# A change to a kernel

A Trainium2 kernel in raw Bass. Each change is traced through the code before it is run; then its result is given, and at the end why.

## The inputs

From the reference program:

~~~python
D_MODEL = 1024
BATCH = 1
SEQ = 512
DEPTH = 1
CTX_LEN = 256
GRID_W = 64
RET_W = D_MODEL // 2
RET_HEADS = 4
RET_HEAD_DIM = RET_W // RET_HEADS
FOURIER_W = D_MODEL - RET_W
FOURIER_GROUPS = 4
FOURIER_GROUP_DIM = FOURIER_W // FOURIER_GROUPS
MIX_W = RET_W + FOURIER_W
IN_W = 4 * RET_W + FOURIER_W
D_FF = ((8 * D_MODEL // 3 + 127) // 128) * 128
CONV_WIDTH = 3
CHUNK = 128
ROPE_BASE = 10000.0
NORM_EPS = 1e-6
N_MOD = 6
CONV_WIDTH_2 = D_MODEL // 2
CONV_KERNEL = 31
N_HEADS = 8
HEAD_DIM = 64
ATT_WIDTH = N_HEADS * HEAD_DIM
N_BRANCH = 2
D_FF_2 = -(-8 * D_MODEL // (3 * 256)) * 256
IN_COLS = 2 * CONV_WIDTH_2 + 3 * ATT_WIDTH + N_BRANCH * D_MODEL
Q_BLOCK = 128
EPS = 1e-6
_drawn_inputs = setup_inputs
def setup_inputs(seed=0):
    out = dict(first_inputs(seed))
    for name, value in second_inputs(seed + 1).items():
        if name != "x":
            out[name + "_2"] = value
    return out
def setup_inputs(seed=0):
    import zlib
    import numpy as np
    out = dict(_drawn_inputs(seed))
    spreads = {}
    factors = {'conv_b': 5.012,
     'pre_mix_g_2': 5.974,
     'post_mix_g_2': 6.766,
     'pre_ffn_g_2': 16.84,
     'post_ffn_g_2': 29.122,
     'conv_b_2': 8.0,
     'conv_ln_g_2': 29.369,
     'conv_ln_b_2': 28.141}
    for name, (base, spread) in spreads.items():
        noise = np.random.default_rng([zlib.crc32(name.encode()), seed]).standard_normal(out[name].shape)
        drawn = base * np.exp(spread * noise) if base else spread * noise
        out[name] = __import__('jax').numpy.asarray(drawn.astype(out[name].dtype))
    for name, factor in factors.items():
        out[name] = (out[name] * factor).astype(out[name].dtype)
    return out
~~~

## The kernel

This version passes the check below. Parts that the changes do not touch are left out, as marked.

~~~python
from contextlib import ExitStack
import numpy as np
import concourse.bass as bass
from concourse import mybir
P = 128
D, L, LC = 1024, 512, 256
KT = D // P
TT, TC = L // P, LC // P
HEADS, HD = 4, 128
RET = HEADS * HD
GROUPS = 4
FF = ((8 * D // 3 + 127) // 128) * 128
FT = FF // P
ROW = 64
NH2, HD2 = 8, 64
CW = 512
CT = CW // P
# ... lines 18 to 21 left out
C_KV, C_Q, C_F, C_DFT, C_G = 0, 4, 6, 8, 10
C_OUT = 12
C_UP = 16
C_DOWN = C_UP + FT
C_U = C_DOWN + 12
C_K2, C_V2, C_Q2, C_GATES = C_U + 4, C_U + 6, C_U + 8, C_U + 10
C_MERGE = C_GATES + 8
C_O = C_MERGE + 4
C_UP2 = C_O + 4
C_DOWN2 = C_UP2 + FT
# ... lines 32 to 38 stand in the diff
        ("cw2", TAPS * CT), ("cb2", CT), ("lng", CT), ("lnb", CT), ("dec", 2 * HEADS), ("mpos", 2 * TC)]
# ... lines 40 to 52 left out
SHIFT_AT, SCALE_AT, GATE_AT = {1: 8, 2: 32, 3: 56}, {1: 16, 2: 40, 3: 64}, {0: 0, 1: 24, 2: 48, 3: 72}
SP_AT = (0, P, 3 * P, 6 * P)
BAND = L + (TT - 1) * P
def build(nc, weights, ada, x_t, ctx_t, vecs, rope, band, pos, csd, masks, out):
    F, R = mybir.dt.float32, mybir.dt.float32r
    ALU, ACT = mybir.AluOpType, mybir.ActivationFunctionType
    mult, add, sub = ALU.mult, ALU.add, ALU.subtract
    stack = ExitStack()
    with stack:
        KB = 1024
        base = [(nc.sbuf_base + 31) // 32 * 32]
        def fix(name, shape, dt=F):
            size = int(np.prod(shape[1:])) * 4
            t = nc.alloc_sbuf_tensor_at(name, shape, dt, offset=base[0])
            base[0] += (size + 31) // 32 * 32
            return t
        def over(name, shape, at, dt=F):
            return nc.alloc_sbuf_tensor_at(name, shape, dt, offset=int(at))
        xT = fix("xT", [P, KT, L])
        H0 = base[0]
        hH, hL = fix("hH", [P, KT, L], R), fix("hL", [P, KT, L], R)
        raw = fix("raw", [P, 2, CH])
        WH, WL = fix("WH", [P, 2, CH], R), fix("WL", [P, 2, CH], R)
        ada_half = fix("ada_half", [P, 2, CH // 2])
        vec = fix("vec", [P, NV])
# ... lines 78 to 83 stand in the diff
        mod0 = fix("mod0", [P, 16, 2])
        mod = fix("mod", [P, 2 * ADA_LATER])
        gm = fix("gm", [P, 2, KT])
        gp = fix("gp", [P, KT])
        lg = fix("lg", [P, 3, 2 * HEADS])
        eps = fix("eps", [P, 1])
        ident2 = fix("ident2", [2, 2])
        zeta = fix("zeta", [P, 2, HEADS, TC])
        U = base[0]
# ... lines 93 to 97 left out
        tmp0 = over("tmp0", [P, 4, L], U + 32 * KB)
        kctmp = over("kctmp", [P, 2, 256], U + 40 * KB)
        sH, sL = over("sH", [P, 2, HEADS, P], U + 48 * KB, R), over("sL", [P, 2, HEADS, P], U + 52 * KB, R)
        hcH, hcL = over("hcH", [P, KT, LC], U + 56 * KB, R), over("hcL", [P, KT, LC], U + 64 * KB, R)
# ... lines 102 to 106 left out
        vcH, vcL = over("vcH", [P, TC, 256], U + 80 * KB, R), over("vcL", [P, TC, 256], U + 82 * KB, R)
        ropeT = over("ropeT", [P, 2, L], U + 84 * KB)
# ... lines 109 to 115 stand in the diff
        comb = over("comb", [P, L], U + 75.5 * KB)
        oT = over("oT", [P, HEADS, L], U + 77.5 * KB)
        fH, fL = over("fH", [P, GROUPS, L], U, R), over("fL", [P, GROUPS, L], U + 8 * KB, R)
# ... lines 119 to 121 left out
        tmp1 = over("tmp1", [P, 4, L], U)
# ... lines 123 to 134 left out
        spF = over("spF", [P, 2, L], H0 + 24 * KB)
# ... lines 136 to 142 stand in the diff
            def __getattr__(self, name):
# ... lines 144 to 150 left out
        def v(name, i, n=1):
            return vec[:, VAT[name] + i:VAT[name] + i + n]
        def step(n, of):
            return 1 if n < of - 1 else 17 - of
# ... lines 155 to 162 left out
            def link(self, ins):
                self.n += 1
                ins.then_inc(self.sem, 1)
                self.eng.wait_ge(self.sem, self.n if self.extra is None else self.extra + self.n)
# ... lines 167 to 172 left out
        def _(sp):
# ... lines 174 to 191 left out
            def load_chunk(c, slot):
                sp.wait_ge(s.lo_done, c - 1)
                sp.dma_start(raw[:, slot, :], weights[c]).then_inc(raw_in[slot], 16)
# ... lines 195 to 198 left out
            def load_job(a):
                for j in range(2):
                    load_half_job(a, j)
            job = 1
            for c in range(2, C_UP + 3):
# ... lines 204 to 227 stand in the diff
            sp.dma_start(mask_in[:, :, :], masks).then_inc(s.mask_in, 16)
            with sp.Fori((C_MERGE + 2) // 2, N_CHUNKS // 2) as i:
# ... lines 230 to 236 left out
        def _(pool):
# ... lines 238 to 240 left out
        def _(act):
            A = nc.scalar.activation
            own = Chain(act, s.act_own)
            def split_hi(c, slot, first=False):
                act.wait_ge(raw_in[slot], c * 8 + 16 - 8 * slot)
# ... lines 246 to 264 stand in the diff
                    act.wait_ge(s.csq_used, k - 1)
                A(scratch[:, k % 2, 0:LC], ctxT[:, k, :], ACT.Square).then_inc(s.csq_ready, 1)
            def squares_of_x(m):
                for k in range(KT):
# ... lines 269 to 271 left out
                            act.wait_ge(s.csq_used, KT)
# ... lines 273 to 286 stand in the diff
            act.wait_ge(s.lg_ready, 1)
            for d in range(2):
                for h in range(HEADS):
                    A(zeta[:, d, h, :], v("mpos", d * TC, TC), ACT.Exp,
                      scale=lg[:, 0, d * HEADS + h:d * HEADS + h + 1]).then_inc(s.zeta_exp, 1)
            act.wait_ge(s.csd_in, 16)
            A(csdH[:, :], csd_in[:, :], ACT.Copy).then_inc(s.csd_hi, 1)
            split_hi(0, 0, True)
            for q in range(4):
# ... lines 296 to 307 stand in the diff
                    act.wait_ge(summed, i - 1)
                A(tmp[0:64, i % 2, :], pb[64:128, :], ACT.Copy)
                A(tmp[64:128, i % 2, :], pb[0:64, :], ACT.Copy).then_inc(swapped, 1)
                act.wait_ge(summed, i + 1)
                A(dst[:, head, :], tmp[:, 2 + i % 2, :], ACT.Copy).then_inc(hi, 1)
# ... lines 313 to 316 left out
            for p in range(2):
# ... lines 318 to 332 left out
                act.wait_ge(s.mm_done, done(2 * p + 1, 2, 3))
                A(vcH[:, :, :], bank[2][:, :].rearrange("p (t e) -> p t e", t=2), ACT.Copy).then_inc(s.vc_hi, 1)
            for p in range(2):
                split_hi(C_Q + p + 1, 1 - p)
                for n in range(2):
# ... lines 338 to 367 stand in the diff
                    i = 2 * g + n
                    if g == GROUPS:
# ... lines 370 to 379 left out
            for p in range(2):
                split_hi(C_G + p + 1, 1 - p)
                for n in range(2):
                    i = 2 * p + n
                    act.wait_ge(s.mm_done, done(C_G + p, n, 2))
                    if i >= 2:
                        act.wait_ge(s.mix_lo, GROUPS + i - 1)
                    A(scratch[:, i % 2, :], bank[n][:, :], ACT.Silu).then_inc(s.g_silu, 1)
                    act.wait_ge(s.g_mul, i + 1)
# ... lines 389 to 411 stand in the diff
                            split_hi(c0 + 3 * p + j + 1, (3 * p + j + 1) % 2)
# ... lines 413 to 431 stand in the diff
            split_hi(C_UP + 1, 1)
            with act.Fori(0, FT // 2) as i:
                for j in range(2):
                    for x, tmp in enumerate((tA, tB)):
                        act.wait_ge(s.mm_done, 32 * i + done(C_UP + j, x, 2))
# ... lines 437 to 455 left out
            for c0, ready in ((C_K2, s.k2_hi), (C_V2, s.v2_hi), (C_Q2, s.q2_hi)):
                for i in range(4):
# ... lines 458 to 466 left out
                    else:
                        A(q2H[:, i, :], bank[i][:, :], ACT.Copy, scale=HD2 ** -0.5).then_inc(ready, 1)
            for p in range(8):
                split_hi(C_GATES + p + 1, (p + 1) % 2)
                for n in range(2):
# ... lines 472 to 478 stand in the diff
                w = P * (i % 4 + 1)
# ... lines 480 to 489 left out
            for i in range(4 * NH2 + 5):
# ... lines 491 to 500 left out
                if i >= 8 and i % 4 == 0:
# ... lines 502 to 504 left out
                    A(q2H[r:r + 64, h // 2, :], bank[4 + h % 2][r:r + 64, :], ACT.Copy).then_inc(s.o2_hi, 1)
            for k in range(CT):
                act.wait_ge(s.ln_center, k + 1)
                if k >= 2:
# ... lines 509 to 515 stand in the diff
                A(cH[:, k, :], cacc[:, k, :], ACT.Copy).then_inc(s.c_hi, 1)
# ... lines 517 to 533 left out
        def _(dve):
            V = nc.vector
            TT_, TS, STT = V.tensor_tensor, V.tensor_scalar, V.scalar_tensor_tensor
# ... lines 537 to 540 left out
            def ada_half_job(a, slot, half, c_col):
                dve.wait_ge(ada_in[half], 16 * a + 16)
                for k in range(4):
                    w = ada_half[:, half, 256 * k:256 * k + 256]
                    if half == k == 0:
                        ins = TS(ada_acc[:, slot, :], w, c_col(0), None, mult)
                    else:
                        ins = STT(ada_acc[:, slot, :], w, c_col(4 * half + k), ada_acc[:, slot, :], mult, add)
                    if k < 3:
                        own.link(ins)
                    else:
                        ins.then_inc(s.ada_read, 1)
                        dve.wait_ge(s.ada_read, 2 * a + (half + 1))
            def ada_job(a, slot, c_col, first=False):
                if not first:
                    dve.wait_ge(s.ada_summed, a - 1)
                for half in range(2):
                    ada_half_job(a, slot, half, c_col)
            ada_next = [0]
            def ada_now():
# ... lines 561 to 580 stand in the diff
            own.link(TS(lg[:, 0, :], dec, 0.0, None, ALU.min))
            dve.wait_ge(s.lg_ln, 1)
# ... lines 583 to 588 stand in the diff
            TT_(csdL[:, :], csd_in[:, :], csdH[:, :], sub).then_inc(s.csd_lo, 1)
            split_lo(0, 0)
            dve.wait_ge(s.mod0_done, 4)
            for j in range(2):
# ... lines 593 to 607 stand in the diff
                    dve.wait_ge(s.rope_in, 16)
# ... lines 609 to 647 left out
            for p in range(2):
# ... lines 649 to 652 left out
                if p == 0:
# ... lines 654 to 694 stand in the diff
                for n in range(2):
# ... lines 696 to 714 left out
            def post_gain(m):
                at = GATE_AT[m]
                own.link(TT_(gp[:, :], mod[:, at:at + KT], v(f"p{m}", 0, KT), mult))
# ... lines 718 to 727 stand in the diff
                if m == 3:
# ... lines 729 to 738 stand in the diff
                    split_lo(c0 + p + 1, (p + 1) % 2)
                    for _ in range(jobs):
# ... lines 741 to 744 left out
            def down_phase(m, c0, free0, skip):
                post_gain(m)
                for p in range(4):
                    for j in range(3):
# ... lines 749 to 769 stand in the diff
                for j in range(2):
# ... lines 771 to 779 left out
                    for x, (t, b, w) in enumerate(views):
                        STT(t[:, :, 0:ROW - 1], b[:, :, 1:ROW], vec[:, bass.ds(2 * i + w + 4 * FT, 1)],
                            t[:, :, 0:ROW - 1], mult, add).then_inc(s.bank_free, 1)
                    split_lo(2 * i + (C_UP + j + 2), j)
                    dve.wait_ge(s.bank_free, 4 * i + (B_UP + 2 * j + 2))
                    dve.wait_ge(s.ffn_silu, 2 * i + (j + 1))
# ... lines 786 to 801 stand in the diff
                    o = conv_n[0]
# ... lines 803 to 805 left out
                    shift, k = divmod(o, CT)
# ... lines 807 to 861 left out
            own.link(TS(rstd[:, :], bank[6][:, :], 1.0 / CW, None, mult))
# ... lines 863 to 869 stand in the diff
                dve.wait_ge(s.c_hi, k + 1)
                TT_(cL[:, k, :], cacc[:, k, :], cH[:, k, :], sub).then_inc(s.c_lo, 1)
# ... lines 872 to 896 left out
        def _(pe):
# ... lines 898 to 906 left out
            def project(o, slot, n, src_h, src_l, ks, start=True, stop=True, ready=None):
                for x, (kb, k) in enumerate(ks):
                    if ready is not None:
                        pe.wait_ge(ready[0], ready[1] + k + 1)
                    wh, wl = wblock(slot, kb, P * n, P * n + P)
                    ins = mm3(o, wh, wl, src_h[:, k, :], src_l[:, k, :], start and x == 0, stop and x == len(ks) - 1)
                return ins
            ALL = [(k, k) for k in range(KT)]
            ada_next = [0]
            def ada_sum(a, slot, col):
                pe.wait_ge(s.ada_read, 2 * a + 2)
                for j in range(2):
                    ins = mm(bank[7][:, col(j)], ada_acc[:, slot, P * j:P * j + P], ones[:, 0:1], start=True, stop=True,
                             skip_group_check=True)
                ins.then_inc(s.ada_summed, 1)
            def ada_now():
                a = ada_next[0] - 1
# ... lines 924 to 930 stand in the diff
                pe.wait_ge(ready, count)
                ins = mm(bank[b][:, 0:width], ones[:, :], src, start=(n == 0), stop=(n == of - 1))
                ins.then_inc(final if n == of - 1 and final is not None else done_s, 1)
# ... lines 934 to 1011 left out
            for p in range(2):
                have(C_Q + p)
                for n in range(2):
# ... lines 1015 to 1018 left out
                    project(bank[n][:, :], p, n, hH, hL, ALL).then_inc(s.mm_done, step(n, 2))
                if p == 0:
# ... lines 1021 to 1026 stand in the diff
                if i < TT * HEADS:
                    h, j = divmod(i, TT)
                    if i >= 2:
                        pe.wait_ge(s.a_mul, i - 1)
# ... lines 1031 to 1033 left out
                if i >= 2:
                    h, j = divmod(i - 2, TT)
                    pe.wait_ge(s.a_lo, i - 1)
                    if j == 0 and h >= 2:
                        pe.wait_ge(s.o_sum, h - 1)
# ... lines 1039 to 1049 stand in the diff
                    for d in range(2):
# ... lines 1051 to 1070 stand in the diff
                        for half in range(2):
                            ts = slice(P * (2 * n + half), P * (2 * n + half) + P)
# ... lines 1073 to 1091 left out
            for p in range(2):
                have(C_G + p)
                for n in range(2):
                    if p:
                        pe.wait_ge(s.g_silu, n + 1)
                    else:
# ... lines 1098 to 1107 stand in the diff
                    mm(bank[5][:, :], ones[:, :], scratch[:, k % 2, :], start=(k == 0), stop=(k == KT - 1))\
# ... lines 1109 to 1111 left out
            def out_phase(m, c0, free0, src_h, src_l, ready, jobs=0):
                for p in range(4):
                    have(c0 + p)
                    for n in range(2):
# ... lines 1116 to 1118 left out
                        else:
# ... lines 1120 to 1130 stand in the diff
                for p in range(4):
                    for j in range(3):
# ... lines 1133 to 1135 left out
                        for n in range(2):
# ... lines 1137 to 1139 left out
                            ins = project(bank[t % 4][:, :], c % 2, n, GH, GL, ks, j == 0, j == 2,
                                          ready=(ready, 0) if p == 0 and n == 0 else None)
                            if j == 2:
# ... lines 1143 to 1155 stand in the diff
            out_phase(0, C_OUT, B_OUT, mixH, mixL, None, 1)
            with pe.Fori(0, FT // 2) as i:
# ... lines 1158 to 1169 left out
            for i in range(4):
                have(C_U + i)
                for x in range(2):
# ... lines 1173 to 1178 stand in the diff
                    if n == 0:
# ... lines 1180 to 1269 left out
def col(i, width=P):
# ... lines 1271 to 1273 left out
    def put(c, w, cols, at=0):
# ... lines 1275 to 1332 left out
    decays = np.concatenate([np.asarray(ret_decay_fwd)[0], np.asarray(ret_decay_bwd)[0]])
# ... lines 1334 to 1352 left out
~~~

## The check

Each version is built for the chip and then run in the instruction-level simulator with its race detector on. The run must end, and the outputs must be finite and agree with the reference within bounds. A version can fail by a data race, a semaphore race, a deadlock, NaN or inf, wrong values, a read of memory that it has not written, or a refusal by the build. The simulator fills memory that was never written with NaN and refuses most reads of bytes that still belong to an earlier tile.

## Change 1, to the kernel above

~~~diff
--- before.py
+++ after.py
@@ -32,7 +32,7 @@
 N_CHUNKS = C_DOWN2 + 12
 ADA_FIRST = 8
 ADA_LATER = 40
-JOBS_UP = 18
+JOBS_UP = 14
 JOBS_DOWN = JOBS_UP + FT // 2
 VECS = [("c", KT), ("cc", KT), ("c2", KT), ("b_ada", 48), ("b_ada2", 48), ("g0", KT), ("p0", KT), ("g1", KT),
         ("p1", KT), ("g2", KT), ("p2", KT), ("g3", KT), ("p3", KT), ("cw", 3 * 2 * FT), ("cb", 2 * FT),
@@ -78,6 +78,7 @@
         ones = fix("ones", [P, P])
         csil = fix("csil", [P, KT, 2])
         csil2 = fix("csil2", [P, KT])
+        csil_up = fix("csil_up", [P, FT // 2, KT])
         rstd = fix("rstd", [P, L])
         scratch = fix("scratch", [P, 2, L])
         ada_acc = fix("ada_acc", [P, 2, 256])
@@ -109,7 +110,8 @@
         bandT = over("bandT", [P, BAND], U + 88 * KB)
         posT = over("posT", [P, L], U + 91.5 * KB)
         csdH, csdL = over("csdH", [P, 256], U + 93.5 * KB, R), over("csdL", [P, 256], U + 94.5 * KB, R)
-        decay = over("decay", [P, BAND], U + 56 * KB)
+        decay = (over("decay0", [P, BAND], U + 56 * KB), over("decay1", [P, BAND], U + 96 * KB))
+        sqacc = over("sqacc", [P, L], U + 99.5 * KB)
         xi = over("xi", [P, 2, L], U + 59.5 * KB)
         aF = over("aF", [P, 2, L], U + 63.5 * KB)
         aH, aL = over("aH", [P, 2, L], U + 67.5 * KB, R), over("aL", [P, 2, L], U + 71.5 * KB, R)
@@ -136,7 +138,7 @@
         atF = over("atF", [P, 2, L], H0 + 28 * KB)
         mask_in = over("mask_in", [P, 4, P], H0 + 28 * KB)
         cH, cL = over("cH", [P, CT, L], H0, R), over("cL", [P, CT, L], H0 + 8 * KB, R)
-        assert U + 96 * KB <= nc.sbuf_usable_end, (U, nc.sbuf_usable_end)
+        assert U + 101.5 * KB <= nc.sbuf_usable_end, (U, nc.sbuf_usable_end)
         bank = [stack.enter_context(nc.psum_tensor(f"bank{i}", [P, 512], F)) for i in range(8)]
         sems = {}
         class Sems:
@@ -204,24 +206,23 @@
                 load_chunk(c, c % 2)
                 if c == 2 or c - 2 in (C_DFT + 1, C_G):
                     continue
-                for _ in range(5 if c - 2 == C_F else 1):
-                    load_job(job)
-                    job += 1
-            assert job == 19, job
+                load_job(job)
+                job += 1
+            assert job == JOBS_UP + 1, job
             load_chunk(C_UP + 3, 1)
             with sp.Fori(0, FT // 2) as i:
                 for j in range(2):
                     load_chunk(2 * i + (C_UP + 4 + j), j)
                     load_half_job(i + JOBS_UP + 1, j)
             load_job(JOBS_DOWN + 1)
-            with sp.Fori(0, 4) as i:
+            with sp.Fori(0, 6) as i:
                 for j in range(2):
                     load_chunk(2 * i + (C_DOWN + 4 + j), j)
                     load_job(2 * i + (JOBS_DOWN + 2 + j))
-            load_chunk(C_DOWN + 12, 0)
+            load_chunk(C_DOWN + 16, 0)
             load_job(ADA_LATER - 1)
-            load_chunk(C_DOWN + 13, 1)
-            with sp.Fori((C_DOWN + 14) // 2, (C_MERGE + 2) // 2) as i:
+            load_chunk(C_DOWN + 17, 1)
+            with sp.Fori((C_DOWN + 18) // 2, (C_MERGE + 2) // 2) as i:
                 for j in range(2):
                     load_chunk(2 * i + j, j)
             sp.wait_ge(s.mm_done, 16 * C_MERGE)
@@ -246,19 +247,20 @@
                 if not first:
                     act.wait_ge(s.mm_done, 16 * c - 16)
                 A(WH[:, slot, :], raw[:, slot, :], ACT.Copy).then_inc(s.hi_done, 1)
-            def norm_hi(m, tmp, hi, width, mul_s, aff_s, done_s, shift, gain):
+            def norm_hi(m, tmp, hi, width, mul_s, done_s, shift):
                 for k in range(KT):
-                    t = tmp[:, k % 4, 0:width]
-                    if k % 2 == 0:
-                        act.wait_ge(mul_s, m * KT + k + 1)
-                        own.link(A(t, t, ACT.Identity, bias=shift(k), scale=gain(k)))
-                    else:
-                        act.wait_ge(aff_s, m * (KT // 2) + k // 2 + 1)
-                    A(hi[:, k, :], t, ACT.Copy).then_inc(done_s, 1)
+                    act.wait_ge(mul_s, m * KT + k + 1)
+                    A(hi[:, k, :], tmp[:, k % 4, 0:width], ACT.Identity, bias=shift(k)).then_inc(done_s, 1)
+            def inverse_root(to, mean_of, scale, ready):
+                own.link(A(to, mean_of, ACT.Ln, bias=eps[:, :], scale=scale))
+                A(to, to, ACT.Exp, scale=-0.5).then_inc(ready, 1)
+            def pin_ln_exp():
+                act.preload_act_table_set("natural_log_exp_and_others")
             act.wait_ge(s.vec_in, 16)
             A(csil[:, :, 0], v("c", 0, KT), ACT.Silu).then_inc(s.csil_ready, 1)
             A(csil[:, :, 1], v("cc", 0, KT), ACT.Silu).then_inc(s.csil_ready, 1)
             A(csil2[:, :], v("c2", 0, KT), ACT.Silu).then_inc(s.csil_ready, 1)
+            pin_ln_exp()
             act.wait_ge(s.ctx_in, 16)
             for k in range(KT):
                 if k >= 2:
@@ -273,14 +275,14 @@
                     else:
                         act.wait_ge(s.x_new, (m - 1) * KT + k + 1)
                         if k < 2:
-                            act.wait_ge(s.ysq_used, m * KT)
+                            act.wait_ge(s.ystat_done, m)
                     if k >= 2:
                         act.wait_ge(s.xsq_used, m * KT + k - 1)
                     A(scratch[:, k % 2, :], xT[:, k, :], ACT.Square).then_inc(s.xsq_ready, 1)
             squares_of_x(0)
             act.wait_ge(s.csq_used, KT)
             act.wait_ge(s.eps_ready, 1)
-            A(rstd[:, 0:LC], bank[6][:, 0:LC], ACT.Sqrt, bias=eps[:, :], scale=1.0 / D).then_inc(s.croot_ready, 1)
+            inverse_root(rstd[:, 0:LC], bank[6][:, 0:LC], 1.0 / D, s.croot_ready)
             act.wait_ge(s.lg_abs, 1)
             own.link(A(lg[:, 1, :], lg[:, 1, :], ACT.Exp))
             A(lg[:, 1, :], lg[:, 1, :], ACT.Ln, bias=1.0).then_inc(s.lg_ln, 1)
@@ -296,12 +298,11 @@
                 act.wait_ge(s.mod0_sum, 2 * q + 2)
                 A(m0row[:, 4 * P * q:4 * P * (q + 1)], bank[q][0:2, :], ACT.Copy).then_inc(s.mod0_row, 1)
             act.wait_ge(s.mod0_ready, 2)
-            norm_hi(0, tmp0, hcH, LC, s.cnorm_mul, s.cnorm_aff, s.hc_hi, lambda k: mod0[:, k, 1:2],
-                    lambda k: gm[:, 1, k:k + 1])
+            norm_hi(0, tmp0, hcH, LC, s.cnorm_mul, s.hc_hi, lambda k: mod0[:, k, 1:2])
             act.wait_ge(s.cnorm_mul, KT)
             act.wait_ge(s.xsq_used, KT)
-            A(rstd[:, :], bank[5][:, :], ACT.Sqrt, bias=eps[:, :], scale=1.0 / D).then_inc(s.xroot_ready, 1)
-            norm_hi(0, tmp0, hH, L, s.norm_mul, s.norm_aff, s.h_hi, lambda k: mod0[:, k, 0:1], lambda k: gm[:, 0, k:k + 1])
+            inverse_root(rstd[:, :], bank[5][:, :], 1.0 / D, s.xroot_ready)
+            norm_hi(0, tmp0, hH, L, s.norm_mul, s.h_hi, lambda k: mod0[:, k, 0:1])
             def rope_tile(i, tmp, pb, dst, head, done, swapped, summed, hi):
                 act.wait_ge(s.mm_done, done)
                 if i >= 2:
@@ -338,30 +339,49 @@
                     rope_tile(2 * p + n, qtmp, bank[n], qH, 2 * p + n, done(C_Q + p, n, 2), s.q_swap, s.q_sum, s.q_hi)
                 if p == 0:
                     states_hi(1)
-            for h in range(HEADS):
+            pin_ln_exp()
+            def decays(h):
                 act.wait_ge(s.decay_arg, h + 1)
-                A(decay[:, :], decay[:, :], ACT.Exp).then_inc(s.decay_ready, 1)
+                A(decay[h % 2][:, :], decay[h % 2][:, :], ACT.Exp).then_inc(s.decay_ready, 1)
+            def token_decays(h):
                 if h:
                     act.wait_ge(s.cross_read, h)
                 A(xi[:, 0, :], posT[:, :], ACT.Exp, scale=lg[:, 0, h:h + 1]).then_inc(s.xi_ready, 1)
                 A(xi[:, 1, :], posT[:, :], ACT.Exp, scale=lg[:, 1, HEADS + h:HEADS + h + 1],
                   bias=lg[:, 2, HEADS + h:HEADS + h + 1]).then_inc(s.xi_ready, 1)
-                for j in range(TT):
-                    i = TT * h + j
-                    act.wait_ge(s.a_mul, i + 1)
-                    if i >= 2:
-                        act.wait_ge(s.pv_done, i - 1)
-                    A(aH[:, i % 2, :], aF[:, i % 2, :], ACT.Copy).then_inc(s.a_hi, 1)
+            def o_square(h):
                 act.wait_ge(s.o_sum, h + 1)
                 A(scratch[:, 1, :], oT[:, h, :], ACT.Square).then_inc(s.osq_ready, 1)
+            def o_root(h):
                 act.wait_ge(s.ostat_done, h + 1)
-                A(scratch[:, 0, :], bank[1][:, :], ACT.Sqrt, bias=eps[:, :], scale=1.0 / HD).then_inc(s.oroot_ready, 1)
+                if h:
+                    act.wait_ge(s.o_norm, h)
+                inverse_root(rstd[:, :], bank[1][:, :], 1.0 / HD, s.oroot_ready)
+            decays(0)
+            token_decays(0)
+            for i in range(TT * HEADS):
+                h, j = divmod(i, TT)
+                act.wait_ge(s.a_mul, i + 1)
+                if i >= 2:
+                    act.wait_ge(s.pv_done, i - 1)
+                A(aH[:, i % 2, :], aF[:, i % 2, :], ACT.Copy).then_inc(s.a_hi, 1)
+                if j == 1 and h < HEADS - 1:
+                    decays(h + 1)
+                if j == 1 and h:
+                    o_square(h - 1)
+                if j == 3 and h < HEADS - 1:
+                    token_decays(h + 1)
+                if j == 3 and h:
+                    o_root(h - 1)
+            o_square(HEADS - 1)
             for p in range(2):
                 split_hi(C_F + p + 1, 1 - p)
                 for n in range(2):
                     i = 2 * p + n
                     act.wait_ge(s.mm_done, done(C_F + p, n, 2))
-                    A(fH[:, i, :], bank[n][:, :], ACT.Copy).then_inc(s.f_hi, 1)
+                    A(fH[:, i, :], bank[2 + n][:, :], ACT.Copy).then_inc(s.f_hi, 1)
+                    if i == 0:
+                        o_root(HEADS - 1)
             split_hi(C_DFT + 1, 1)
             for g in range(GROUPS + 1):
                 for n in range(2):
@@ -389,23 +409,26 @@
                     A(mixH[:, i, :], scratch[:, i % 2, :], ACT.Copy).then_inc(s.mix_hi, 1)
             def out_squares(m, n, done_at):
                 act.wait_ge(s.mm_done, done_at)
-                if n >= 2:
-                    act.wait_ge(s.ysq_used, m * KT + n - 1)
+                if n >= 3:
+                    act.wait_ge(s.ysq_used, 6 * m + n - 2)
                 elif m == 0:
                     act.wait_ge(s.mix_lo, KT)
                 elif m == 2:
                     act.wait_ge(s.mg_lo, KT)
-                A(scratch[:, n % 2, :], bank[n % 4][:, :], ACT.Square).then_inc(s.ysq_ready, 1)
+                to = sqacc[:, :] if n == 0 else scratch[:, n % 2, :]
+                A(to, bank[n % 4][:, :], ACT.Square).then_inc(s.ysq_ready, 1)
             def out_root(m):
-                act.wait_ge(s.ysq_used, (m + 1) * KT)
-                A(rstd[:, :], bank[4][:, :], ACT.Sqrt, bias=eps[:, :], scale=1.0 / D).then_inc(s.root_ready, 1)
+                act.wait_ge(s.ystat_done, m + 1)
+                inverse_root(rstd[:, :], bank[4][:, :], 1.0 / D, s.root_ready)
             def out_norm_square(m, c0):
+                pin_ln_exp()
                 for p in range(4):
                     split_hi(c0 + p + 1, (p + 1) % 2)
                     for n in range(2):
                         out_squares(m, 2 * p + n, done(c0 + p, n, 2))
                 out_root(m)
             def down_square(m, c0, skip):
+                pin_ln_exp()
                 for p in range(4):
                     for j in range(3):
                         if 3 * p + j != skip:
@@ -413,19 +436,17 @@
                     for n in range(2):
                         out_squares(m, 2 * p + n, done(c0 + 3 * p + 2, n, 2))
                 out_root(m)
-            def shift_gain(m):
-                at = SHIFT_AT[m]
-                return lambda k: mod[:, at + k:at + k + 1], lambda k: gm[:, 0, k:k + 1]
             def x_root(m):
                 act.wait_ge(s.xsq_used, (m + 1) * KT)
                 if m:
                     act.wait_ge(s.x_new, m * KT)
-                A(rstd[:, :], bank[5][:, :], ACT.Sqrt, bias=eps[:, :], scale=1.0 / D).then_inc(s.xroot_ready, 1)
+                inverse_root(rstd[:, :], bank[5][:, :], 1.0 / D, s.xroot_ready)
             def next_norm(m):
                 squares_of_x(m)
                 x_root(m)
                 act.wait_ge(s.gm_ready, m)
-                norm_hi(m, tmp1, hH, L, s.norm_mul, s.norm_aff, s.h_hi, *shift_gain(m))
+                at = SHIFT_AT[m]
+                norm_hi(m, tmp1, hH, L, s.norm_mul, s.h_hi, lambda k: mod[:, at + k:at + k + 1])
             out_norm_square(0, C_OUT)
             next_norm(1)
             act.preload_act_table(ACT.Silu)
@@ -472,7 +493,7 @@
                     i = 2 * p + n
                     act.wait_ge(s.mm_done, done(C_GATES + p, n, 2))
                     A(gates[:, i, :], bank[i % 4][:, :], ACT.Sigmoid).then_inc(s.gate_sig, 1)
-            act.preload_act_table_set("natural_log_exp_and_others")
+            pin_ln_exp()
             act.wait_ge(s.mask_in, 16)
             A(maskR[:, :, :], mask_in[:, :, :], ACT.Copy).then_inc(s.mask_ready, 1)
             def attn_exp(i):
@@ -509,7 +530,7 @@
                     act.wait_ge(s.lnsq_used, k - 1)
                 A(scratch[:, k % 2, :], cacc[:, k, :], ACT.Square).then_inc(s.lnsq_ready, 1)
             act.wait_ge(s.lnvar_done, 1)
-            A(rstd[:, :], bank[5][:, :], ACT.Sqrt, bias=eps[:, :], scale=1.0 / CW).then_inc(s.lnroot_ready, 1)
+            inverse_root(rstd[:, :], bank[5][:, :], 1.0 / CW, s.lnroot_ready)
             for k in range(CT):
                 act.wait_ge(s.ln_mul, k + 1)
                 own.link(A(cacc[:, k, :], cacc[:, k, :], ACT.Silu, scale=v("lng", k), bias=v("lnb", k)))
@@ -561,20 +582,17 @@
                 a = ada_next[0]
                 ada_next[0] += 1
                 ada_job(a, a % 2, (lambda k: csil[:, k, 0:1]) if a < 16 else (lambda k: csil2[:, k:k + 1]), a < 2)
-            def norm_lo(m, tmp, src, width, hi, lo, shift, gain, mul_s, aff_s, hi_s, lo_s):
+            def norm_lo(m, tmp, src, width, hi, lo, shift, gain, mul_s, hi_s, lo_s):
                 for k in range(KT + 2):
                     if k < KT:
-                        t = tmp[:, k % 4, 0:width]
                         if k >= 4:
                             dve.wait_ge(lo_s, m * KT + k - 3)
-                        TT_(t, src[:, k, :], rstd[:, 0:width], mult).then_inc(mul_s, 1)
-                        if k % 2:
-                            dve.wait_ge(mul_s, m * KT + k + 1)
-                            TS(t, t, gain(k), shift(k), mult, add).then_inc(aff_s, 1)
+                        STT(tmp[:, k % 4, 0:width], src[:, k, :], gain(k), rstd[:, 0:width], mult, mult)\
+                            .then_inc(mul_s, 1)
                     if k >= 2:
                         q = k - 2
                         dve.wait_ge(hi_s, m * KT + q + 1)
-                        TT_(lo[:, q, :], tmp[:, q % 4, 0:width], hi[:, q, :], sub).then_inc(lo_s, 1)
+                        STT(lo[:, q, :], tmp[:, q % 4, 0:width], shift(q), hi[:, q, :], add, sub).then_inc(lo_s, 1)
             dve.wait_ge(s.vec_in, 16)
             dec = v("dec", 0, 2 * HEADS)
             STT(lg[:, 1, :], dec, -1.0, dec, mult, ALU.min).then_inc(s.lg_abs, 1)
@@ -583,6 +601,9 @@
             own.link(TT_(lg[:, 0, :], lg[:, 0, :], lg[:, 1, :], sub))
             TS(lg[:, 1, :], lg[:, 0, :], -1.0, None, mult)
             TS(lg[:, 2, :], lg[:, 0, :], float(L + 1), None, mult).then_inc(s.lg_ready, 1)
+            dve.wait_ge(s.csil_ready, 3)
+            for i in range(FT // 2):
+                own.link(V.tensor_copy(csil_up[:, i, :], csil[:, :, 0] if JOBS_UP + i < 16 else csil2[:, :]))
             dve.wait_ge(s.zeta_exp, 2 * HEADS)
             own.link(TS(zeta[:, :, :, :], zeta[:, :, :, :], HD ** -0.5, None, mult))
             dve.wait_ge(s.csd_hi, 1)
@@ -593,15 +614,15 @@
                 b3 = bank[4][:, 0:32].rearrange("p (n j) -> p n j", j=2)
                 own.link(TT_(mod0[:, :, j], b3[:, :, j], v("b_ada", 0, 16), add))
                 STT(gm[:, j, :], mod0[:, 8:16, j], 1.0, v("g0", 0, KT), add, mult).then_inc(s.mod0_ready, 1)
+            dve.wait_ge(s.mod0_ready, 2)
             dve.wait_ge(s.croot_ready, 1)
-            own.link(V.reciprocal(rstd[:, 0:LC], rstd[:, 0:LC]))
             dve.wait_ge(s.xsq_used, KT)
             norm_lo(0, tmp0, ctxT, LC, hcH, hcL, lambda k: mod0[:, k, 1:2], lambda k: gm[:, 1, k:k + 1],
-                    s.cnorm_mul, s.cnorm_aff, s.hc_hi, s.hc_lo)
+                    s.cnorm_mul, s.hc_hi, s.hc_lo)
+            dve.wait_ge(s.hc_lo, KT)
             dve.wait_ge(s.xroot_ready, 1)
-            own.link(V.reciprocal(rstd[:, :], rstd[:, :]))
             norm_lo(0, tmp0, xT, L, hH, hL, lambda k: mod0[:, k, 0:1], lambda k: gm[:, 0, k:k + 1],
-                    s.norm_mul, s.norm_aff, s.h_hi, s.h_lo)
+                    s.norm_mul, s.h_hi, s.h_lo)
             def rope_tile(i, tmp, pb, hi, lo, head, done_at, swapped, summed, hi_s, lo_s):
                 dve.wait_ge(s.mm_done, done_at)
                 if i == 0:
@@ -654,41 +675,63 @@
                     states_lo(1)
                 ada_now()
             dve.wait_ge(s.band_in, 16)
-            for h in range(HEADS):
-                own.link(TS(decay[:, :], bandT[:, :], lg[:, 1, HEADS + h:HEADS + h + 1], None, mult))
-                STT(decay[:, :], bandT[:, :], lg[:, 0, h:h + 1], decay[:, :], mult, ALU.min).then_inc(s.decay_arg, 1)
-                dve.wait_ge(s.decay_ready, h + 1)
-                for j in range(TT + 1):
-                    i = TT * h + j
-                    if j < TT:
-                        dve.wait_ge(s.s_done, i + 1)
-                        if i >= 2:
-                            dve.wait_ge(s.a_lo, i - 1)
-                        at = (TT - 1 - j) * P
-                        STT(aF[:, i % 2, :], bank[4 + i % 2][:, :], HD ** -0.5, decay[:, at:at + L], mult, mult)\
-                            .then_inc(s.a_mul, 1)
-                    if j:
-                        dve.wait_ge(s.a_hi, i)
-                        TT_(aL[:, (i - 1) % 2, :], aF[:, (i - 1) % 2, :], aH[:, (i - 1) % 2, :], sub)\
-                            .then_inc(s.a_lo, 1)
+            def decay_args(h):
+                if h >= 2:
+                    dve.wait_ge(s.a_mul, TT * (h - 1))
+                own.link(TS(decay[h % 2][:, :], bandT[:, :], lg[:, 1, HEADS + h:HEADS + h + 1], None, mult))
+                STT(decay[h % 2][:, :], bandT[:, :], lg[:, 0, h:h + 1], decay[h % 2][:, :], mult, ALU.min)\
+                    .then_inc(s.decay_arg, 1)
+            def cross(h):
                 dve.wait_ge(s.cross_done, h + 1)
                 dve.wait_ge(s.xi_ready, 2 * h + 2)
+                if h:
+                    dve.wait_ge(s.o_sum, h)
                 TT_(comb[:, :], bank[2][:, :], xi[:, 0, :], mult)
                 TT_(scratch[:, 0, :], bank[3][:, :], xi[:, 1, :], mult).then_inc(s.cross_read, 1)
+            def cross_sum(h):
                 dve.wait_ge(s.cross_read, h + 1)
                 own.link(TT_(comb[:, :], comb[:, :], scratch[:, 0, :], add))
+            def o_add(h):
                 dve.wait_ge(s.pv_done, TT * h + TT)
                 TT_(oT[:, h, :], bank[6 if h % 2 == 0 else 0][:, :], comb[:, :], add).then_inc(s.o_sum, 1)
+            def o_scale(h):
                 dve.wait_ge(s.oroot_ready, h + 1)
-                own.link(V.reciprocal(scratch[:, 0, :], scratch[:, 0, :]))
-                TT_(oT[:, h, :], oT[:, h, :], scratch[:, 0, :], mult).then_inc(s.o_norm, 1)
-                ada_now()
+                TT_(oT[:, h, :], oT[:, h, :], rstd[:, :], mult).then_inc(s.o_norm, 1)
+            decay_args(0)
+            for i in range(TT * HEADS + 1):
+                h, j = divmod(i, TT)
+                if i < TT * HEADS:
+                    if j == 0:
+                        dve.wait_ge(s.decay_ready, h + 1)
+                    dve.wait_ge(s.s_done, i + 1)
+                    if i >= 2:
+                        dve.wait_ge(s.a_lo, i - 1)
+                    at = (TT - 1 - j) * P
+                    STT(aF[:, i % 2, :], bank[4 + i % 2][:, :], HD ** -0.5, decay[h % 2][:, at:at + L], mult, mult)\
+                        .then_inc(s.a_mul, 1)
+                if i:
+                    dve.wait_ge(s.a_hi, i)
+                    TT_(aL[:, (i - 1) % 2, :], aF[:, (i - 1) % 2, :], aH[:, (i - 1) % 2, :], sub)\
+                        .then_inc(s.a_lo, 1)
+                if j == 0 and h < HEADS - 1:
+                    decay_args(h + 1)
+                if j == 0 and h >= 2:
+                    o_scale(h - 2)
+                if j == 1 and h:
+                    o_add(h - 1)
+                if j == 2:
+                    cross(h)
+                if j == 3:
+                    cross_sum(h)
+            o_add(HEADS - 1)
             for p in range(2):
                 split_lo(C_F + p + 1, 1 - p)
                 for n in range(2):
                     i = 2 * p + n
                     dve.wait_ge(s.f_hi, i + 1)
-                    TT_(fL[:, i, :], bank[n][:, :], fH[:, i, :], sub).then_inc(s.f_lo, 1)
+                    TT_(fL[:, i, :], bank[2 + n][:, :], fH[:, i, :], sub).then_inc(s.f_lo, 1)
+                    if i == 0:
+                        o_scale(HEADS - 1)
                 ada_now()
             split_lo(C_DFT + 1, 1)
             for g in range(GROUPS + 1):
@@ -718,10 +761,15 @@
             def out_tile(m, n):
                 dve.wait_ge(s.ysq_ready, m * KT + n + 1)
                 TS(yT[:, n, :], bank[n % 4][:, :], gp[:, n:n + 1], None, mult).then_inc(s.bank_free, 1)
+                if 1 <= n < KT - 1:
+                    if n > 1:
+                        dve.wait_ge(s.ysq_used, 6 * m + n - 1)
+                    TT_(sqacc[:, :], sqacc[:, :], scratch[:, n % 2, :], add).then_inc(s.ysq_used, 1)
             def add_and_norm(m, free0):
                 dve.wait_ge(s.root_ready, m + 1)
-                own.link(V.reciprocal(rstd[:, :], rstd[:, :]))
                 dve.wait_ge(s.bank_free, free0 + KT)
+                if m == 0:
+                    modulation(13, 8, 24, 2)
                 for k in range(KT):
                     own.link(TT_(yT[:, k, :], yT[:, k, :], rstd[:, :], mult))
                     TT_(xT[:, k, :], xT[:, k, :], yT[:, k, :], add).then_inc(s.x_new, 1)
@@ -729,10 +777,10 @@
                     return
                 at = SCALE_AT[m + 1]
                 STT(gm[:, 0, :], mod[:, at:at + KT], 1.0, v(f"g{m + 1}", 0, KT), add, mult).then_inc(s.gm_ready, 1)
+                dve.wait_ge(s.gm_ready, m + 1)
                 dve.wait_ge(s.xroot_ready, m + 2)
-                own.link(V.reciprocal(rstd[:, :], rstd[:, :]))
                 norm_lo(m + 1, tmp1, xT, L, hH, hL, lambda k: mod[:, SHIFT_AT[m + 1] + k:SHIFT_AT[m + 1] + k + 1],
-                        lambda k: gm[:, 0, k:k + 1], s.norm_mul, s.norm_aff, s.h_hi, s.h_lo)
+                        lambda k: gm[:, 0, k:k + 1], s.norm_mul, s.h_hi, s.h_lo)
             def out_phase(m, c0, free0, jobs=0):
                 post_gain(m)
                 for p in range(4):
@@ -749,21 +797,19 @@
                         if 3 * p + j != skip:
                             split_lo(c0 + 3 * p + j + 1, (3 * p + j + 1) % 2)
                         a = JOBS_DOWN + 3 * p + j
-                        if m == 1 and a < ADA_LATER:
+                        if m == 1:
                             ada_job(a, (a + 1) % 2, lambda k: csil2[:, k:k + 1])
                     out_tile(m, 2 * p)
-                    if m == 1 and p == 3:
-                        dve.wait_ge(s.ada_summed, ADA_LATER)
-                        own.link(TT_(mod[:, 32:80], bank[7][:, 32:80], v("b_ada2", 0, 48), add))
                     out_tile(m, 2 * p + 1)
                 add_and_norm(m, free0)
-            dve.wait_ge(s.ada_summed, 13)
-            TT_(mod[:, 0:24], bank[7][:, 0:24], v("b_ada", 16, 24), add).then_inc(s.mod_read, 1)
-            dve.wait_ge(s.mod_read, 1)
+            def modulation(summed, a, b, read):
+                dve.wait_ge(s.ada_summed, summed)
+                bias = v("b_ada", 16 + a, b - a) if b <= 32 else v("b_ada2", a - 32, b - a)
+                TT_(mod[:, a:b], bank[7][:, a:b], bias, add).then_inc(s.mod_read, 1)
+                dve.wait_ge(s.mod_read, read)
+            modulation(9, 0, 8, 1)
             out_phase(0, C_OUT, B_OUT, 1)
             assert ada_next[0] == JOBS_UP, ada_next
-            dve.wait_ge(s.ada_summed, 17)
-            TT_(mod[:, 24:32], bank[7][:, 24:32], v("b_ada", 40, 8), add).then_inc(s.mod_read, 1)
             split_lo(C_UP + 1, 1)
             with dve.Fori(0, FT // 2) as i:
                 own.enter(i, 2 * (2 + 3))
@@ -786,16 +832,22 @@
                     TT_(tB[:, j, :], tA[:, j, :], tB[:, j, :], mult).then_inc(s.ffn_mul, 1)
                     if j == 0:
                         dve.wait_ge(s.ada_summed, i + JOBS_UP)
-                    ada_half_job(i + JOBS_UP, 1, j, lambda k: csil2[:, k:k + 1])
+                    ada_half_job(i + JOBS_UP, 1, j, lambda k: csil_up[:, bass.ds(i, 1), k])
                     dve.wait_ge(s.ffn_hi, 2 * i + (j + 1))
                     TT_(GL[:, bass.ds(2 * i + j, 1), :], tB[:, j:j + 1, :], GH[:, bass.ds(2 * i + j, 1), :], sub)\
                         .then_inc(s.ffn_lo, 1)
             own.leave(FT // 2)
+            modulation(JOBS_DOWN - 1, 24, 32, 3)
+            modulation(JOBS_DOWN - 1, 32, 48, 4)
             down_phase(1, C_DOWN, B_DOWN, 0)
             for i in range(4):
                 split_lo(C_U + i + 1, (i + 1) % 2)
                 dve.wait_ge(s.u_sig, i + 1)
                 TT_(uT[:, i, :], bank[2 * (i % 2)][:, :], scratch[:, i % 2, :], mult).then_inc(s.bank_free, 2)
+                a = JOBS_DOWN + 12 + i
+                if a < ADA_LATER:
+                    ada_job(a, (a + 1) % 2, lambda k: csil2[:, k:k + 1])
+            modulation(ADA_LATER, 48, 80, 5)
             conv_n = [0]
             def conv_taps(count):
                 for _ in range(count):
@@ -863,7 +915,6 @@
             for k in range(CT):
                 TT_(cacc[:, k, :], cacc[:, k, :], rstd[:, :], sub).then_inc(s.ln_center, 1)
             dve.wait_ge(s.lnroot_ready, 1)
-            own.link(V.reciprocal(rstd[:, :], rstd[:, :]))
             for k in range(CT):
                 TT_(cacc[:, k, :], cacc[:, k, :], rstd[:, :], mult).then_inc(s.ln_mul, 1)
             for k in range(CT):
@@ -924,7 +975,7 @@
                 ada_next[0] += 1
                 if a < 0:
                     return
-                if a == 13:
+                if a == 9:
                     pe.wait_ge(s.mod_read, 1)
                 ada_sum(a, a % 2, lambda j: slice(2 * a + j, 2 * a + j + 1))
             def stat(b, src, width, ready, count, done_s, n, of, final):
@@ -1021,6 +1072,11 @@
                     pe.wait_ge(s.kc_lo, 4)
                     states(1)
                 ada_now()
+            def o_stat(h):
+                pe.wait_ge(s.osq_ready, h + 1)
+                if h:
+                    pe.wait_ge(s.oroot_ready, h)
+                mm(bank[1][:, :], ones[:, :], scratch[:, 1, :], start=True, stop=True).then_inc(s.ostat_done, 1)
             pe.wait_ge(s.q_lo, 4)
             pe.wait_ge(s.state_lo, 2)
             for i in range(TT * HEADS + 2):
@@ -1039,11 +1095,7 @@
                     hs = slice(P * h, P * h + P)
                     mm3(bank[6 if h % 2 == 0 else 0][:, :], vH[:, j, hs], vL[:, j, hs], aH[:, (i - 2) % 2, :],
                         aL[:, (i - 2) % 2, :], j == 0, j == TT - 1).then_inc(s.pv_done, 1)
-                    if j == TT - 1:
-                        pe.wait_ge(s.osq_ready, h + 1)
-                        mm(bank[1][:, :], ones[:, :], scratch[:, 1, :], start=True, stop=True).then_inc(s.ostat_done, 1)
-                        ada_now()
-                if i < TT * HEADS and i % TT == 3:
+                if i < TT * HEADS and i % TT == 0:
                     h = i // TT
                     if h:
                         pe.wait_ge(s.cross_read, h)
@@ -1051,20 +1103,25 @@
                         ins = mm3(bank[2 + d][:, :], sH[:, d, h, :], sL[:, d, h, :], qH[:, h, :], qL[:, h, :],
                                   True, True)
                     ins.then_inc(s.cross_done, 1)
+                if TT <= i < TT * HEADS and i % TT == 3:
+                    o_stat(i // TT - 1)
             for p in range(2):
                 have(C_F + p)
                 for n in range(2):
                     if p:
                         pe.wait_ge(s.f_lo, n + 1)
                     else:
-                        pe.wait_ge(s.o_norm, HEADS)
-                    project(bank[n][:, :], p, n, hH, hL, ALL).then_inc(s.mm_done, step(n, 2))
+                        pe.wait_ge(s.cross_read, HEADS)
+                    project(bank[2 + n][:, :], p, n, hH, hL, ALL).then_inc(s.mm_done, step(n, 2))
+                    if p == n == 0:
+                        o_stat(HEADS - 1)
                 ada_now()
             have(C_DFT + 1)
             pe.wait_ge(s.csd_lo, 1)
-            pe.wait_ge(s.f_lo, GROUPS)
+            pe.wait_ge(s.oroot_ready, HEADS)
             for g in range(GROUPS + 1):
                 if g < GROUPS:
+                    pe.wait_ge(s.f_lo, g + 1)
                     for n in range(2):
                         if g:
                             pe.wait_ge(s.fc_lo, 2 * (g - 1) + n + 1)
@@ -1098,10 +1155,11 @@
                         pe.wait_ge(s.fc_lo, 2 * GROUPS)
                     project(bank[n][:, :], p, n, hH, hL, ALL).then_inc(s.mm_done, step(n, 2))
                 ada_now()
-            def out_stat(m, n):
-                pe.wait_ge(s.ysq_ready, m * KT + n + 1)
-                mm(bank[4][:, :], ones[:, :], scratch[:, n % 2, :], start=(n == 0), stop=(n == KT - 1))\
-                    .then_inc(s.ysq_used, 1)
+            def out_stat(m):
+                pe.wait_ge(s.ysq_used, 6 * m + 6)
+                mm(bank[4][:, :], ones[:, :], sqacc[:, :], start=True, stop=False)
+                pe.wait_ge(s.ysq_ready, (m + 1) * KT)
+                mm(bank[4][:, :], ones[:, :], scratch[:, 1, :], start=False, stop=True).then_inc(s.ystat_done, 1)
             def x_stats(m):
                 for k in range(KT):
                     pe.wait_ge(s.xsq_ready, m * KT + k + 1)
@@ -1120,11 +1178,9 @@
                             pe.wait_ge(s.g_silu, 4)
                         project(bank[t % 4][:, :], p % 2, n, src_h, src_l, ALL, ready=ready)\
                             .then_inc(s.mm_done, step(n, 2))
-                        if t:
-                            out_stat(m, t - 1)
                     for _ in range(jobs):
                         ada_now()
-                out_stat(m, KT - 1)
+                out_stat(m)
                 if m < 3:
                     x_stats(m + 1)
             def down_phase(m, c0, free0, ready):
@@ -1143,13 +1199,11 @@
                                 ins.then_inc(s.mm_done, step(n, 2))
                             elif n == 1:
                                 ins.then_inc(s.mm_done, 16)
-                            if j == 0 and t >= 2:
-                                out_stat(m, t - 2)
                         if m == 1:
                             a = JOBS_DOWN - 1 + 3 * p + j
+                            pe.wait_ge(s.mod_read, 4)
                             ada_sum(a, (a + 1) % 2, lambda jj: slice(2 * a + jj, 2 * a + jj + 1))
-                out_stat(m, KT - 2)
-                out_stat(m, KT - 1)
+                out_stat(m)
                 if m < 3:
                     x_stats(m + 1)
             pe.wait_ge(s.mix_lo, KT)
@@ -1173,6 +1227,8 @@
                     free(B_U + 2 * i + x)
                     project(bank[2 * (i % 2) + x][:, :], i % 2, x, hH, hL, ALL,
                             ready=(s.h_lo, 2 * KT) if i == x == 0 else None).then_inc(s.mm_done, step(x, 2))
+                a = JOBS_DOWN + 11 + i
+                ada_sum(a, (a + 1) % 2, lambda jj: slice(2 * a + jj, 2 * a + jj + 1))
             for c0, free0 in ((C_K2, B_K2), (C_V2, B_V2), (C_Q2, B_Q2)):
                 for i in range(4):
                     c, n = c0 + i // 2, i % 2
~~~

### Trace

1. The diff in order.
- `JOBS_UP` 18 to 14, so `JOBS_DOWN` 29 to 25.
- New `csil_up`; `decay` becomes two tiles; new `sqacc`; the assert goes to 101.5 KB.
- SP: one job per chunk, a loop of 6, later chunk numbers.
- ACT: `norm_hi` folds the shift; `inverse_root` (Ln, Exp) replaces Sqrt and reciprocal; retention heads are pipelined; F uses banks 2 and 3; squares go to `sqacc` or scratch.
- DVE: `norm_lo`, `csil_up` copies, the pipelined heads, adds into `sqacc`, `modulation`, jobs in the U phase.
- PE: `o_stat`, cross at `i % TT == 0`, one `out_stat` per phase, sums moved.

2. Space. With CH = 2048 (`ada_half` holds 4 blocks of 256), the fixed tiles total: 49152 (xT, hH, hL), 49152 (raw, WH, WL), 8192, vec 2048, ones 512, csil 64, csil2 32, csil_up 352, rstd 2048, scratch 4096, ada_acc 2048, and 768 for the rest. That is 118464. Adding 103936 gives 222400 plus the base, against 229376 physical bytes. The old sum, 216416, already exceeds 208 KiB, so the builder does not reserve the full 16 KiB here. The exact limit is not printed, so a small risk stays open. `decay1` is 896 × 4 = 3584 bytes at 96 to 99.5 KB and `sqacc` is at 99.5 to 101.5 KB. The old assert ended at 96 KB, so no older overlay reaches either.

3. SP jobs. `c` runs 2 to 18, 17 trips, less c = 2, 11, 12: 14 jobs, so job ends at 15 = `JOBS_UP + 1`. The FFN loop loads 15 to 25, then 26, then 27 to 38, then 39. Chunks run 42 to 53, then 54, 55, then 56 to 69. Nothing is skipped.

4. Can chunk and job waits cross? In the down phase DVE step s splits chunk 39+s (40 first) and reads job 25+s. Chunk 42 needs `lo_done` 41, met by splitting 40; job 27 follows and is needed at s = 2. In U, DVE splits 51, 52, 53, 54 and reads jobs 37, 38, 39. Chunk 54 needs the split of 52, which precedes job 38; job 39 follows it. No cycle.

5. Sums. PE's 10 `ada_now` calls before `out_phase` make 9 sums. DVE waits 9 and reads columns 0:8 (jobs 0 to 3); PE's a = 9 waits `mod_read` 1. In `out_phase` the sums reach 13, which `modulation(13, 8, 24, 2)` waits for; PE's next sum is behind `h_lo` of norm 1, later on DVE. The up loop sums 13 to 23 if its left-out line follows `JOBS_UP`. DVE then waits 24 and reads 24:48, jobs 12 to 23, and PE waits `mod_read` 4. Down sums are 24 to 35 and U sums 36 to 39, so `modulation(40, 48, 80, 5)` is reached. Slot parity is unchanged, 18 to 14 and 29 to 25. Job 38 in U waits sum 37, made by PE at i = 0. Biases: columns 24:32 take `b_ada` 40:48, columns 32:80 take `b_ada2` 0:48.

6. Does a job get the wrong conditioning? Jobs 14 and 15 belong to the first model. `csil[:, :, 0] if JOBS_UP + i < 16` gives i = 0, 1 the first vector and the other nine `csil2`. The wait `csil_ready` 3 covers all three Silu writes, and every copy is linked. `csil_up[:, bass.ds(i, 1), k]` is [P, 1], a legal scalar.

7. Norms. DVE writes src·gain·rstd; ACT rounds it plus shift; DVE computes (tmp + shift) − hi. Tile k reuses slot k%4 after `lo_s` k−3. `tmp0` is reused by the x norm without a wait in its first four trips, and the added `dve.wait_ge(s.hc_lo, KT)` closes that. ACT overwrites rstd only after `cnorm_mul` KT. The removed links left `mod0_ready` and `gm_ready` unobserved; both waits were added. rsqrt as exp(−0.5·ln) is positive and finite thanks to eps, and the pinned set has both functions.

8. Retention, first trips. DVE i = 0: `a_mul` 1, `decay_args(1)`. ACT i = 1: `decays(1)`. DVE i = 2: `cross(0)` with `cross_done` 1 from PE i = 0 and `xi_ready` 2. ACT i = 3: `token_decays(1)` waits `cross_read` 1. DVE i = 4: `decay_args(2)` waits `a_mul` 4 before overwriting decay0. DVE i = 5: `o_add(0)` waits `pv_done` 4, which PE gives at i = 5 after `a_lo` 4. ACT i = 5 squares into scratch 1; PE i = 7 does `o_stat(0)`; ACT i = 7 writes rstd; DVE i = 8 scales.

9. Middle and last. PE i = 10 (head 2 into bank 6) waits `o_sum` 1, given at DVE i = 5. ACT i = 11 writes rstd after `o_norm` 1. `comb` is rewritten after `o_sum` h. Bank 1 is rewritten after `oroot_ready` h. DVE i = 16 does `o_scale(2)`, fed by PE's `o_stat(2)` at i = 15. Then `o_add(3)` waits `pv_done` 16. No trip waits on a later one.

10. F phase. PE writes banks 2 and 3 after `cross_read` 4. PE projects n = 0, then `o_stat(3)` with `osq_ready` 4, which ACT raised before splitting. ACT copies tile 0, then roots. DVE subtracts, then scales. Could DFT now overwrite banks early? The G phase frees bank n by `fc_lo`, which indicates the first stage uses banks 0 and 1. `oroot_ready` HEADS frees bank 1, and `f_lo` 1 follows `o_add(3)` for bank 0. The second stage's bank is left out, but it needs `fc_lo`, which DVE raises after all four `f_lo`.

11. Who observes `o_norm` 4 before DVE reads oT in G? No wait names it. `f_lo` 2 is a later DVE increment which PE awaits before work DVE waits for. The Trainium skill's VectorE page makes a same-engine read need a semaphore; here the round trip through PE supplies one, and many instructions intervene.

12. Squares, m = 0: n = 0 to `sqacc`, n = 1 to scratch 1, n = 2 to scratch 0, after `mix_lo` 8. n = 3 waits `ysq_used` 1, n = 7 waits 5: each frees its scratch half. DVE adds n = 1 to 6, six increments, so the base is 6m. PE waits 6m + 6, then `ysq_ready` 8(m+1), and sums `sqacc` with scratch 1, which holds n = 7. All eight squares are counted once. For m ≥ 1, `sqacc` is rewritten after ACT saw `ystat_done` m. `squares_of_x` waits `ystat_done`, which also follows the add of n = 6.

13. Moving the last bank 7 read past U: DVE does it before its conv and K2 work, so later bank users depending on that work follow it. For m = 2, columns 32:48 were read before the down phase; gate 48 is read well before the merge.

14. Weighing. No certain fault appears on the printed lines. The riskiest access is rstd shared between `o_root(h)` on ACT and `o_scale(h - 1)` on DVE, closed by `act.wait_ge(s.o_norm, h)`. What remains are the unprinted space limit and the left-out loop lines. The forecast is a pass.

Verdict before the run: it passes the check (chance of passing: 80 in 100).

### Result

The version passed the check.

## Why change 1 passed

A near version failed with a data race:

~~~text
RaceCondition: Single-core race (core 0)
READ(gm_65) without proper synchronization with prior op WRITE(gm_65) which is DVE instruction #12, but this READ is only synchronized with DVE instructions through #11.
Prior Instruction I-1999 : DVE TensorScalarPtr wait:S[dve_own]>=5 out=[dt.float32@gm_65_set+8:[[16, 128], [1, 8]]] in=[dt.float32@mod0_63_set+17:[[32, 128], [2, 8]], 1, dt.float32@vec_56_set+120:[[508, 128], [1, 8]]] op0=AluOpType.add reverse0=False op1=AluOpType.mult reverse1=False apply_transpose=False is_tensor_scalar_addr=False is_scalar_tensor_tensor=True is_tensor_tensor_scan=False negate_second_output=False  update:S[mod0_ready]++1
[cut]
~~~

From that version to this one (the hunks that bear on the fault; 3 others are left out):

~~~diff
--- before.py
+++ after.py
@@ -611,8 +615,10 @@
                 own.link(TT_(mod0[:, :, j], b3[:, :, j], v("b_ada", 0, 16), add))
                 STT(gm[:, j, :], mod0[:, 8:16, j], 1.0, v("g0", 0, KT), add, mult).then_inc(s.mod0_ready, 1)
+            dve.wait_ge(s.mod0_ready, 2)
             dve.wait_ge(s.croot_ready, 1)
             dve.wait_ge(s.xsq_used, KT)
             norm_lo(0, tmp0, ctxT, LC, hcH, hcL, lambda k: mod0[:, k, 1:2], lambda k: gm[:, 1, k:k + 1],
                     s.cnorm_mul, s.hc_hi, s.hc_lo)
+            dve.wait_ge(s.hc_lo, KT)
             dve.wait_ge(s.xroot_ready, 1)
             norm_lo(0, tmp0, xT, L, hH, hL, lambda k: mod0[:, k, 0:1], lambda k: gm[:, 0, k:k + 1],
@@ -772,4 +778,5 @@
                 at = SCALE_AT[m + 1]
                 STT(gm[:, 0, :], mod[:, at:at + KT], 1.0, v(f"g{m + 1}", 0, KT), add, mult).then_inc(s.gm_ready, 1)
+                dve.wait_ge(s.gm_ready, m + 1)
                 dve.wait_ge(s.xroot_ready, m + 2)
                 norm_lo(m + 1, tmp1, xT, L, hH, hL, lambda k: mod[:, SHIFT_AT[m + 1] + k:SHIFT_AT[m + 1] + k + 1],
~~~

The version holds because a wait covers the write of the gain that `norm_lo` reads as `gain(k)` in its DVE instructions (now in every trip; before, only in the `TS` of odd `k`). The easiest break was the last `STT(gm[:, j, :], ...)`, which only increments `mod0_ready` and is not linked. Before the change, `own.link(V.reciprocal(rstd[:, 0:LC], rstd[:, 0:LC]))` stood between that write and the norm, and its wait covered earlier DVE work. With the reciprocals gone, `dve.wait_ge(s.mod0_ready, 2)` does this.

The near version lacked the line. Its message names the write at `gm_65_set+8`, reading `mod0_63_set+17` and updating `mod0_ready`: this is j = 1, instruction #12. The read is synchronized only through #11. The reader is not printed; likely it is the context norm's `gm[:, 1, k:k + 1]`.

The rule comes from the message, and the Trainium skill's VectorE page agrees: in-order issue and the DRAIN do not make a same-engine read-after-write safe, above all for a [P,1] operand.

`dve.wait_ge(s.gm_ready, m + 1)` closes the same gap for later norms, and `dve.wait_ge(s.hc_lo, KT)` orders the reuse of `tmp0`. The three left-out hunks are not printed. The line offsets fit the `csil_up` lines, so the near version likely used `csil2` for jobs 14 and 15, which belong to `csil`; that would give wrong values, but it was not run past the race.

On a chip. No chip run of this version is shown, and a pass in the simulator leaves that open.

The trace in hindsight. The forecast was right. Step 7 decided it: it saw that the removed links left `mod0_ready` and `gm_ready` unobserved and quoted the `hc_lo` wait. Step 6 closed the other real risk: `JOBS_UP + i < 16` holds for i = 0 and 1 only. Recounted: 118464 + 103936 = 222400 bytes, 14 jobs, 9 sums, and 24 sums after the up loop. The pass settles the space doubt of step 2 and, for the checker, the open ends of steps 5, 10, 11 and 13. Those rested on left-out lines: the up loop's PE sum, the DFT banks, the G read of `oT`, and whether bank 7 has a later user. Step 11's "many instructions intervene" is no ordering argument; its PE round trip is inferred.

To carry over. When a linked instruction is removed from a VectorE stream, list every earlier unlinked write whose completion its wait also covered, and check that a wait or an explicit drain that covers that write now precedes the first same-engine read, above all of a [P,1] operand.
